# A change to a kernel

A Trainium2 kernel in raw Bass. Each change is traced through the code before it is run; then its result is given, and at the end why.

## The inputs

From the reference program:

~~~python
D_MODEL = 1024
BATCH = 1
SEQ = 256
DEPTH = 2
HEAD_DIM = 64
ATT_HEADS = (D_MODEL // 2) // HEAD_DIM
ATT_WIDTH = ATT_HEADS * HEAD_DIM
DILATED_BRANCHES = ((128, 1), (512, 4), (2048, 16))
ATT_BLOCK = 128
CONV_WIDTH = D_MODEL // 4
CONV_K = 3
GLA_HEADS = 4
GLA_VAL_WIDTH = D_MODEL // 4
GLA_KEY_WIDTH = GLA_VAL_WIDTH // 2
GLA_DV = GLA_VAL_WIDTH // GLA_HEADS
GLA_DK = GLA_KEY_WIDTH // GLA_HEADS
GLA_GATE_RANK = 16
GLA_GATE_TAU = 16.0
GLA_CHUNK = 32
MIX_WIDTH = ATT_WIDTH + CONV_WIDTH + GLA_VAL_WIDTH
IN_WIDTHS = (ATT_WIDTH, ATT_WIDTH, ATT_WIDTH,
             CONV_WIDTH, CONV_WIDTH, CONV_WIDTH,
             GLA_KEY_WIDTH, GLA_KEY_WIDTH,
             GLA_VAL_WIDTH, GLA_VAL_WIDTH,
             GLA_GATE_RANK)
IN_TOTAL = sum(IN_WIDTHS)
D_FF_DENSE = 2816
N_EXPERTS = 8
TOP_K = 2
D_FF_EXPERT = 3584
ROPE_THETA = 10000.0
EPS = 1e-6
NEG = -1e30
kernel_name = "hybrid_dilated_conv_gla_moe_trunk"
_drawn_inputs = setup_inputs
def setup_inputs(seed: int = 0) -> dict:
    key = jax.random.key(seed)
    ks = jax.random.split(key, 20)
    n_dense = (DEPTH + 1) // 2
    n_moe = DEPTH // 2
    nrm = jax.random.normal
    f32 = jnp.float32
    return {
        "x": nrm(ks[0], (BATCH, SEQ, D_MODEL), f32),
        "mix_norm": 1.0 + 0.02 * nrm(ks[1], (DEPTH, D_MODEL), f32),
        "w_in": nrm(ks[2], (DEPTH, D_MODEL, IN_TOTAL), f32) * D_MODEL ** -0.5,
        "w_gate_lr": nrm(ks[3], (DEPTH, GLA_GATE_RANK, GLA_KEY_WIDTH), f32) * GLA_GATE_RANK ** -0.5,
        "b_gate_lr": 0.1 * nrm(ks[4], (DEPTH, GLA_KEY_WIDTH), f32),
        "conv_w": nrm(ks[5], (DEPTH, CONV_K, CONV_WIDTH), f32) * CONV_K ** -0.5,
        "gla_norm": 1.0 + 0.02 * nrm(ks[6], (DEPTH, GLA_VAL_WIDTH), f32),
        "w_out": nrm(ks[7], (DEPTH, MIX_WIDTH, D_MODEL), f32) * MIX_WIDTH ** -0.5,
        "ffn_norm": 1.0 + 0.02 * nrm(ks[8], (DEPTH, D_MODEL), f32),
        "dense_w_gate": nrm(ks[9], (n_dense, D_MODEL, D_FF_DENSE), f32) * D_MODEL ** -0.5,
        "dense_w_up": nrm(ks[10], (n_dense, D_MODEL, D_FF_DENSE), f32) * D_MODEL ** -0.5,
        "dense_w_down": nrm(ks[11], (n_dense, D_FF_DENSE, D_MODEL), f32) * D_FF_DENSE ** -0.5,
        "router": nrm(ks[12], (n_moe, D_MODEL, N_EXPERTS), f32) * D_MODEL ** -0.5,
        "exp_w_gate": nrm(ks[13], (n_moe, N_EXPERTS, D_MODEL, D_FF_EXPERT), f32) * D_MODEL ** -0.5,
        "exp_w_up": nrm(ks[14], (n_moe, N_EXPERTS, D_MODEL, D_FF_EXPERT), f32) * D_MODEL ** -0.5,
        "exp_w_down": nrm(ks[15], (n_moe, N_EXPERTS, D_FF_EXPERT, D_MODEL), f32) * D_FF_EXPERT ** -0.5,
        "final_norm": 1.0 + 0.02 * nrm(ks[16], (D_MODEL,), f32),
    }
def setup_inputs(seed=0):
    import zlib
    import numpy as np
    out = dict(_drawn_inputs(seed))
    spreads = {}
    factors = {'gla_norm': 3.219, 'final_norm': 2.866}
    for name, (base, spread) in spreads.items():
        noise = np.random.default_rng([zlib.crc32(name.encode()), seed]).standard_normal(out[name].shape)
        drawn = base * np.exp(spread * noise) if base else spread * noise
        out[name] = __import__('jax').numpy.asarray(drawn.astype(out[name].dtype))
    for name, factor in factors.items():
        out[name] = (out[name] * factor).astype(out[name].dtype)
    return out
~~~

## The kernel

This version passes the check below. Parts that the changes do not touch are left out, as marked.

~~~python
from contextlib import ExitStack
import numpy as np
import concourse.bass as bass
from concourse import mybir
F32 = mybir.dt.float32
F32R = mybir.dt.float32r
I32 = mybir.dt.int32
U32 = mybir.dt.uint32
U8 = mybir.dt.uint8
ALU = mybir.AluOpType
ACT = mybir.ActivationFunctionType
AX_X = mybir.AxisListType.X
P = 128
D = 1024
SEQ = 256
TT = SEQ // P
KT = D // P
DEPTH = 2
EPS = 1e-6
# ... lines 20 to 30 left out
N_EXP = 8
F_EXP = 3584
FB = 256
UNIT = 2048
RAW = 6
SPLIT = 3
MIX_UNITS = 16
DENSE_BLOCKS = F_DENSE // FB
EXP_BLOCKS = F_EXP // FB
DENSE_UNITS = 3 * DENSE_BLOCKS
EXP_UNITS = 3 * EXP_BLOCKS
BASE_MIX = (0, MIX_UNITS + DENSE_UNITS)
BASE_DENSE = MIX_UNITS
BASE_MOE = 2 * MIX_UNITS + DENSE_UNITS
LAST = EXP_BLOCKS - 1
EXP_LAPS = EXP_UNITS // RAW
ALL_UNITS = BASE_MOE + N_EXP * EXP_UNITS
assert DENSE_BLOCKS % 2 == 1 and EXP_BLOCKS % 2 == 0 and EXP_UNITS % RAW == 0
RSQRT_BITS = float(0x5F3759DF)
RS_K = -(0.5 ** (1.0 / 3.0))
# ... lines 51 to 84 left out
    for n, half in enumerate(LEVELS[1:]):
# ... lines 86 to 90 left out
def build(nc, x, stream, w_z, w_gate, conv_w, gla_gain, gains, router, consts, masks, out):
    with ExitStack() as ctx:
        def sb(name, shape, dt=F32):
            return ctx.enter_context(nc.sbuf_tensor(name, shape, dt))
        def sem(name):
            return ctx.enter_context(nc.semaphore(name))
        ps = ctx.enter_context(nc.psum_tensor("ps", [P, 8, 512], F32))
        tokens = nc.dram_tensor("tokens", (SEQ, D), F32).ap()
        outs = nc.dram_tensor("outs", (ROWS, D), F32).ap()
        raw = sb("raw", [P, RAW, UNIT])
        w_hi = sb("w_hi", [P, SPLIT, UNIT], F32R)
        w_lo = sb("w_lo", [P, SPLIT, UNIT], F32R)
# ... lines 103 to 115 left out
        gain = sb("gain", [P, D])
        gate_x = sb("gate_x", [P, 2, FB])
        act_x = sb("act_x", [P, 2, FB])
        aT_hi = sb("aT_hi", [P, 2, 2, P], F32R)
        aT_lo = sb("aT_lo", [P, 2, 2, P], F32R)
# ... lines 121 to 132 left out
        ss = sb("ss", [P, TT, 2])
        rs = sb("rs", [P, 8])
        nwt = sb("nwt", [P, 8])
# ... lines 136 to 157 left out
        hn = big[:, 0:2048].rearrange("p (t d) -> p t d", t=TT)
# ... lines 159 to 184 left out
        probs = (small[:, 0:3 * P], small[:, 3 * P:6 * P], gain[:, 0:3 * P])
        probsT = small[:, 768:1536].rearrange("p (b n) -> p b n", b=2)
        cc = small[:, 1536:2048].rearrange("p (f t) -> p f t", f=2)
        g_qk = act_x[:, :, :]
        bcum = work[:, 768:1024]
        c_gate = gate_x[:, :, :]
        cy = gain[:, 512:1024].rearrange("p (f t) -> p f t", f=2)
        gath = small[:, D:2 * D].rearrange("p (b n) -> p b n", b=2)
# ... lines 193 to 198 stand in the diff
        lg = small[:, 0:16].rearrange("p (t e) -> p t e", t=TT)
        mx8 = small[:, 16:32].rearrange("p (t e) -> p t e", t=TT)
        ixf = small[:, 32:36].rearrange("p (t e) -> p t e", t=TT)
        top1 = small[:, 36:52].rearrange("p (t e) -> p t e", t=TT)
        top2 = small[:, 52:68].rearrange("p (t e) -> p t e", t=TT)
# ... lines 204 to 211 left out
        in_x0, in_x1, in_gain0, in_ident, in_cst, in_mask, in_small, in_gain, in_wz = (
            sem(n) for n in ("in_x0", "in_x1", "in_gain0", "in_ident", "in_cst", "in_mask", "in_small", "in_gain", "in_wz"))
        first_in, first_hi, first_lo = sem("first_in"), sem("first_hi"), sem("first_lo")
        landed = [sem(f"landed{i}") for i in range(RAW)]
        hi_done, lo_done, unit_used = sem("hi_done"), sem("lo_done"), sem("unit_used")
        dve_chain, act_chain, pool_chain = sem("dve_chain"), sem("act_chain"), sem("pool_chain")
        sq_act, hn_done, hnT_ps, hnT_hi, hnT_lo = (sem(n) for n in ("sq_act", "hn_done", "hnT_ps", "hnT_hi", "hnT_lo"))
        gain_used, first_tile, res_done = sem("gain_used"), sem("first_tile"), sem("res_done")
        wz_h, wz_l, zT_ps, zT_cp, zl_ps = (sem(n) for n in ("wz_h", "wz_l", "zT_ps", "zT_cp", "zl_ps"))
        zlog_done, loga_done, b_ps, b_cp = (sem(n) for n in ("zlog_done", "loga_done", "b_ps", "b_cp"))
        rope_mul, rope_add, qT_ps, kT_ps, qT_cp, kT_cp = (sem(n) for n in ("rope_mul", "rope_add", "qT_ps", "kT_ps", "qT_cp", "kT_cp"))
        v_cp, f_cp, t_cp = sem("v_cp"), sem("f_cp"), sem("t_cp")
        s_ps, s_max, s_exp, pT_ps, pT_cp, att_ps, att_norm, att_T, att_hi, att_lo = (
            sem(n) for n in ("s_ps", "s_max", "s_exp", "pT_ps", "pT_cp", "att_ps", "att_norm", "att_T", "att_hi", "att_lo"))
        conv_u, conv_g, conv_out, conv_hi, conv_lo = (sem(n) for n in ("conv_u", "conv_g", "conv_out", "conv_hi", "conv_lo"))
        dec_sub, dec_exp, qe_done, ke_done, lv_ps, lv_cp, o_ps, o_sq, o_done, oT_ps, oT_hi, oT_lo = (
            sem(n) for n in ("dec_sub", "dec_exp", "qe_done", "ke_done", "lv_ps", "lv_cp", "o_ps", "o_sq", "o_done",
                             "oT_ps", "oT_hi", "oT_lo"))
        class FfnSems:
            def __init__(self, name):
                self.gu_first = sem(f"{name}_gu_first")
                self.silu = sem(f"{name}_silu")
                self.mul = sem(f"{name}_mul")
                self.aT_ps = sem(f"{name}_aT_ps")
                self.aT_hi = sem(f"{name}_aT_hi")
                self.aT_lo = sem(f"{name}_aT_lo")
        fd, fm = FfnSems("dense"), FfnSems("moe")
        rt_h, rt_l, lgT_ps, lgT_cp, lg_ps, lg_exp_in, lg_exp, chosen_done, pos_ps, route_done, tok_h, tok_l = (
            sem(n) for n in ("rt_h", "rt_l", "lgT_ps", "lgT_cp", "lg_ps", "lg_exp_in", "lg_exp", "chosen_done", "pos_ps", "route_done", "tok_h", "tok_l"))
        disp_done, ga_ps, ga_act, ga_dve, gaT_ps, ga_hi, ga_lo, slot_ps, slot_cp, y_hi, y_lo = (
            sem(n) for n in ("disp_done", "ga_ps", "ga_act", "ga_dve", "gaT_ps", "ga_hi", "ga_lo", "slot_ps", "slot_cp", "y_hi", "y_lo"))
        sc_ps, sc_add = sem("sc_ps"), sem("sc_add")
# ... lines 244 to 250 stand in the diff
            row = d * RAW + n if row is None else row
            src = stream[row] if isinstance(row, int) else stream[bass.ds(row, 1)].rearrange("a p c -> (a p) c")
            sp.dma_start(raw[:, n % RAW, :], src).then_inc(landed[n % RAW], 16)
        def hi_unit(act, n, d=0):
            act.wait_ge(landed[n % RAW], (d + (n // RAW + 1)) * 16)
            if n >= SPLIT:
                act.wait_ge(unit_used, d * RAW + (n - SPLIT + 1))
            nc.scalar.activation(w_hi[:, n % SPLIT, :], raw[:, n % RAW, :], ACT.Copy).then_inc(hi_done, 1)
        def lo_unit(dve, n, d=0):
            dve.wait_ge(hi_done, d * RAW + (n + 1))
            nc.vector.tensor_tensor(w_lo[:, n % SPLIT, :], raw[:, n % RAW, :], w_hi[:, n % SPLIT, :].bitcast(F32),
                                    ALU.subtract).then_inc(lo_done, 1)
        PASSES = ((0, 0), (1, 0), (0, 1))
        ALL_EXP = N_EXP * EXP_UNITS // RAW
        def w(n, part, a, b):
            return (w_hi, w_lo)[part][:, n % SPLIT, a:b]
        def used(eng, n, d=0):
            eng.wait_ge(unit_used, d * RAW + n)
        block = ctx.enter_context(nc.Block())
        @block.sync
        def _(sp):
            sp.dma_start(h[:, 0, :], x[0, 0:P, :]).then_inc(in_x0, 16)
            sp.dma_start(cst[:, 0:P], consts[:, 0:P]).then_inc(in_ident, 16)
            sp.dma_start(gain[:, :], gains[0:1, :].to_broadcast([P, D])).then_inc(in_gain0, 16)
            sp.dma_start(raw[:, 0, 0:UNIT // 2], stream[0, :, 0:UNIT // 2]).then_inc(first_in, 16)
            sp.dma_start(raw[:, 0, UNIT // 2:UNIT], stream[0, :, UNIT // 2:UNIT]).then_inc(landed[0], 16)
            sp.dma_start(h[:, 1, :], x[0, P:2 * P, :]).then_inc(in_x1, 16)
            load_unit(sp, 1)
            sp.dma_start(cst[:, P:C_ALL], consts[:, P:C_ALL]).then_inc(in_cst, 16)
# ... lines 280 to 283 left out
            with sp.Fori(0, DENSE_UNITS // RAW) as i:
                for j in range(RAW):
                    load_unit(sp, BASE_DENSE + j, i)
            for n in range(BASE_MIX[1] - DENSE_UNITS % RAW, BASE_MOE):
                load_unit(sp, n)
            def expert_rows(row, i, d):
                for j, at in enumerate((3, 4, 2, 6, 7, 5)):
                    load_unit(sp, BASE_MOE + 2 + j, d, row=i * RAW + (row + at))
            for j in range(2):
                load_unit(sp, BASE_MOE + j)
            with sp.Fori(0, N_EXP * EXP_BLOCKS // 2 - 1) as i:
                expert_rows(BASE_MOE, i, i)
            for j, at in enumerate((-3, -2, -4, -1)):
# ... lines 297 to 302 stand in the diff
                    d = k * EXP_LAPS + ALL_EXP
                    for j in range(2):
                        load_unit(sp, BASE_MOE + j, d, row=e * EXP_UNITS + (BASE_MOE + j))
                    with sp.Fori(0, EXP_BLOCKS // 2 - 1) as i:
                        for j, at in enumerate((3, 4, 2, 6, 7, 5)):
# ... lines 308 to 319 stand in the diff
            def link(ins):
                chain[0] += 1
                ins.then_inc(pool_chain, 1)
                pool.wait_ge(pool_chain, chain[0])
            pool.dma_start(wz[:, :, :], w_z[0]).then_inc(in_wz, 16)
            pool.dma_start(wg[:, :], w_gate[0]).then_inc(in_wz, 16)
# ... lines 326 to 334 left out
            for L in range(DEPTH):
                for n, rot in enumerate((rot_q, rot_k)):
                    pool.wait_ge(rope_mul, 2 * L + n + 1)
                    nc.gpsimd.tensor_tensor(rot[:, :, :], rope_t1[:, :, :], rope_t2[:, :, :], ALU.add).then_inc(rope_add, 1)
                pool.wait_ge(dec_exp, L + 1)
                pool.wait_ge(f_cp, 3 * L + 2)
                nc.gpsimd.tensor_tensor(ke[:, :, :], dec[:, :, :],
                                        g_qk[:, 1, :].unsqueeze(1).to_broadcast([P, 8, SEQ]), ALU.mult).then_inc(ke_done, 1)
# ... lines 343 to 350 left out
                nc.gpsimd.tensor_tensor(cy, cy, c_gate, ALU.mult).then_inc(conv_out, 1)
                pool.wait_ge(pT_ps, HEADS * (L + 1))
                pool.wait_ge(conv_lo, L + 1)
                pool.dma_start(gain[:, :], gains[2 * L + 1:2 * L + 2, :].to_broadcast([P, D])).then_inc(in_gain, 16)
                if L == 1:
                    for t in range(TT):
                        pool.wait_ge(hn_done, 12 + 2 * (t + 1))
                        pool.dma_start(tokens[t * P:(t + 1) * P, :], hn[:, t, :]).then_inc(tok_out, 16)
# ... lines 359 to 362 left out
                pool.dma_start(gain[:, :], gains[2 * L + 2:2 * L + 3, :].to_broadcast([P, D])).then_inc(in_gain, 16)
# ... lines 364 to 368 left out
            def gather(e):
# ... lines 370 to 374 left out
                pool.indirect_dma_start(small[:, D:2 * D], None, tokens[:, :],
                                        bass.IndirectOffsetOnAxis(ap=tok_i[:, e:e + 1], axis=0)).then_inc(ga_in, 16)
            gather(0)
            for e in range(N_EXP - 1):
                gather(e + 1)
                pool.wait_ge(y_done, e + 1)
                pool.dma_start(outs[e * P:(e + 1) * P, :], y_sb).then_inc(y_out, 16)
            pool.wait_ge(y_out, 16 * (N_EXP - 1))
            pool.wait_ge(none_out, 16)
            pool.wait_ge(row_done, 1)
            for t in range(TT):
# ... lines 386 to 391 stand in the diff
            def link(ins):
                chain[0] += 1
                ins.then_inc(act_chain, 1)
                act.wait_ge(act_chain, chain[0])
            def copy(dst, src, scale=1.0):
                return nc.scalar.activation(dst, src, ACT.Copy, scale=scale)
            def squares(i, t):
                for half in range(2):
# ... lines 400 to 407 stand in the diff
                    act.wait_ge(hnT_ps, 4 * i + 2 * t + half + 1)
                    copy(xT_hi[:, 4 * half:4 * half + 4, t * P:(t + 1) * P],
                         ps[:, 2 * t + half, :].rearrange("p (k q) -> p k q", k=4)).then_inc(hnT_hi, 1)
            def norm(i, next_unit):
                squares(i, 0)
                hi_unit(act, next_unit)
# ... lines 414 to 416 left out
            def norm_first():
# ... lines 418 to 420 left out
                copy(w_hi[:, 0, 0:UNIT // 2], raw[:, 0, 0:UNIT // 2]).then_inc(first_hi, 1)
                normed_hi(0, 0)
                act.wait_ge(landed[0], 16)
                copy(w_hi[:, 0, UNIT // 2:UNIT], raw[:, 0, UNIT // 2:UNIT]).then_inc(hi_done, 1)
# ... lines 425 to 428 left out
            def mixer(L):
# ... lines 430 to 434 left out
                copy(wz_hi[:, :, :], wz[:, :, :]).then_inc(wz_h, 1)
# ... lines 436 to 441 left out
                copy(zT[0:RANK, :], ps[0:RANK, 7, 0:SEQ]).then_inc(zT_cp, 1)
# ... lines 443 to 450 left out
                copy(qT[:, :, :], ps[:, 4:6, :].rearrange("p b (a t) -> p (b a) t", a=2), -HD ** -0.5).then_inc(qT_cp, 1)
# ... lines 452 to 454 left out
                copy(v_sb[:, :, :], ps[:, 0:2, :]).then_inc(v_cp, 1)
                split(8)
                def probs_exp(hd):
                    pr = probs[hd % 3]
                    act.wait_ge(s_max, HEADS * L + hd + 1)
                    nc.scalar.activation(pr[:, 0:P], pr[:, 0:P], ACT.Exp, bias=nmx[:, 0, hd:hd + 1], scale=-1.0,
                                         accum_out=den[:, 0, hd:hd + 1])
                    nc.scalar.activation(pr[:, P:3 * P], pr[:, P:3 * P], ACT.Exp, bias=nmx[:, 1, hd:hd + 1], scale=-1.0,
                                         accum_out=den[:, 1, hd:hd + 1]).then_inc(s_exp, 1)
# ... lines 464 to 500 left out
                copy(c_gate, ps[:, 1, :].rearrange("p (f t) -> p f t", f=2)).then_inc(conv_g, 1)
# ... lines 502 to 504 left out
                copy(gvo[:, :, :], ps[:, 2:4, :]).then_inc(t_cp, 1)
                split(14)
                act.wait_ge(conv_out, L + 1)
                copy(mixT_hi[:, 4:6, :], cy[:, :, :]).then_inc(conv_hi, 1)
# ... lines 509 to 511 left out
                nc.scalar.activation(osq, ps[:, 4, :], ACT.Square).then_inc(o_sq, 1)
                split(15)
                act.wait_ge(oT_ps, L + 1)
                for f in range(2):
                    copy(mixT_hi[:, 6 + f, :], ps[:, 5 + f, 0:SEQ], gg[:, L, f:f + 1]).then_inc(oT_hi, 1)
            def ffn_block(S, tiles, B, par, n, d=0):
                for t in range(tiles):
                    s = t if tiles == 2 else par
                    if t < tiles - 1:
                        act.wait_ge(S.gu_first, B + 1)
# ... lines 522 to 524 left out
            def ffn_aT(S, tiles, B, par, to_hi=aT_hi):
                act.wait_ge(S.aT_ps, B + 1)
                if tiles == 2:
                    copy(to_hi[:, :, :, :], ps[:, 6 + par, :].rearrange("p (t f q) -> p t f q", t=2, f=2)).then_inc(S.aT_hi, 1)
                else:
                    copy(aT_hi[:, par, :, :], ps[:, 6 + par, 0:FB].rearrange("p (f q) -> p f q", f=2)).then_inc(S.aT_hi, 1)
            def gathered(k):
                act.wait_ge(ga_ps, k + 1)
                copy(gath[:, 0, :], ps[:, 2, :]).then_inc(ga_act, 1)
            def gather_hi(e, q):
                for g in range(2):
                    act.wait_ge(gaT_ps, e * 2 + (g + 1))
                    copy(xT_hi[:, 4 * g:4 * g + 4, q * P:(q + 1) * P],
                         ps[:, 2 + g, :].rearrange("p (k s) -> p k s", k=4)).then_inc(ga_hi, 1)
            def y_copy(e, n, d):
                used(act, n, d)
                if e:
                    act.wait_ge(y_out, 16 * e)
                copy(y_sb, ps[:, 0:2, :].rearrange("p a d -> p (a d)")).then_inc(y_done, 1)
            def expert_out(k, n, d):
# ... lines 545 to 550 stand in the diff
                    B, m = e * EXP_BLOCKS + b, n + 4 + 3 * b
# ... lines 552 to 561 stand in the diff
                        hi_unit(act, m + 2, d)
                    if b == 9 and follow:
                        gather_hi(e + 1, 1 - q)
            def first_block_out(e, n, d):
                hi_unit(act, n + 2, d)
                ffn_block(fm, 1, e * EXP_BLOCKS, 0, n + 2, d)
                hi_unit(act, n + 3, d)
            mixer(0)
            n0 = BASE_DENSE
            hi_unit(act, n0)
# ... lines 572 to 575 left out
            with act.Fori(0, (DENSE_BLOCKS - 1) // 2) as i:
                for p in range(2):
                    B = i * 2 + p
# ... lines 579 to 587 left out
            copy(rt_hi[:, :, :], rt[:, :, :]).then_inc(rt_h, 1)
# ... lines 589 to 595 left out
            for e in range(1, N_EXP - 1):
                expert(e, e % 2, e * EXP_LAPS, True, True)
            last = N_EXP - 1
            act.wait_ge(route_done, 1)
            n_over = act.value_load(over_i[0:1, 0:1], min_val=0, max_val=3)
            expert(last, 1, last * EXP_LAPS, True, False)
            act.wait_ge(end_half, 1)
            act.wait_ge(slot_cp, 3)
            copy(ys_hi[:, 0:512], ps[:, 0, :], w_slot[:, 0:1]).then_inc(end_hi, 1)
            used(act, ALL_UNITS)
# ... lines 606 to 611 stand in the diff
                    e = k + N_EXP
                    d = k * EXP_LAPS + ALL_EXP
                    hi_unit(act, BASE_MOE, d)
                    hi_unit(act, BASE_MOE + 1, d)
                    gathered(k)
                    gather_hi(e, 0)
# ... lines 618 to 624 left out
        def _(dve):
            chain = [0]
            def link(ins):
                chain[0] += 1
                ins.then_inc(dve_chain, 1)
                dve.wait_ge(dve_chain, chain[0])
# ... lines 631 to 638 left out
            def rms(i, t):
                dve.wait_ge(sq_act, 2 * i + t + 1)
                m, y, q = ss[:, t, 0:1], rs[:, t:t + 1], nwt[:, 0:1]
                link(nc.vector.tensor_scalar(m, m, ss[:, t, 1:2], EPS, ALU.add, ALU.add))
                link(nc.vector.tensor_scalar(y.bitcast(I32), m.bitcast(I32), -0.5, RSQRT_BITS, ALU.mult, ALU.add))
                link(nc.vector.scalar_tensor_tensor(out=q, in0=y, scalar=m, in1=y, op0=ALU.mult, op1=ALU.mult))
                r = nwt[:, 1:2]
                link(nc.vector.tensor_scalar(r, q, 0.375 * RS_K, -1.25 * RS_K, ALU.mult, ALU.add))
                link(nc.vector.tensor_scalar(r, r, q, 1.875 * RS_K, ALU.mult, ALU.add))
                link(nc.vector.tensor_tensor(y, y, r, ALU.mult))
                link(nc.vector.scalar_tensor_tensor(out=q, in0=y, scalar=m, in1=y, op0=ALU.mult, op1=ALU.mult))
                link(nc.vector.scalar_tensor_tensor(out=y, in0=q, scalar=-3.0 * RS_K * RS_K, in1=y, op0=ALU.add, op1=ALU.mult))
            def residual(i, t, end):
                if t == 0:
                    dve.wait_ge(first_tile, i)
                else:
                    used(dve, end)
                for half in range(2):
                    c = slice(half * 512, (half + 1) * 512)
                    nc.vector.tensor_tensor(h[:, t, c], h[:, t, c], ps[:, 2 * t + half, :], ALU.add).then_inc(res_done, 1)
            def scale(i, t):
                if i == 0:
                    dve.wait_ge(in_gain0, 16)
                else:
                    dve.wait_ge(in_gain, 16 * i)
# ... lines 664 to 670 stand in the diff
                    hi = xT_hi[:, 4 * half:4 * half + 4, t * P:(t + 1) * P].bitcast(F32)
                    nc.vector.tensor_tensor(xT_lo[:, 4 * half:4 * half + 4, t * P:(t + 1) * P],
                                            ps[:, 2 * t + half, :].rearrange("p (k q) -> p k q", k=4), hi,
                                            ALU.subtract).then_inc(hnT_lo, 1)
            def gain_free(i):
                dve.wait_ge(hn_done, 4 * (i + 1))
                dve.sem_inc(gain_used, 1)
            def norm(i, end, next_unit):
                residual(i, 0, end)
                rms(i, 0)
# ... lines 681 to 694 left out
            def norm_first():
# ... lines 696 to 698 left out
                nc.vector.tensor_tensor(w_lo[:, 0, 0:UNIT // 2], raw[:, 0, 0:UNIT // 2], w_hi[:, 0, 0:UNIT // 2].bitcast(F32),
                                        ALU.subtract).then_inc(first_lo, 1)
                normed_lo(0, 0)
                dve.wait_ge(hi_done, 1)
                nc.vector.tensor_tensor(w_lo[:, 0, UNIT // 2:UNIT], raw[:, 0, UNIT // 2:UNIT],
                                        w_hi[:, 0, UNIT // 2:UNIT].bitcast(F32), ALU.subtract).then_inc(lo_done, 1)
# ... lines 705 to 709 left out
            def rope_mults(first):
# ... lines 711 to 718 left out
                nc.vector.tensor_tensor(t2[:, :, :, half:HD], x[:, :, :, 0:half], s[:, :, :, half:HD],
                                        ALU.mult).then_inc(rope_mul, 1)
            def mixer(L):
# ... lines 722 to 752 left out
                for n, half in enumerate(LEVELS):
                    b3 = bcum[:, :].rearrange("p (i j) -> p i j", j=2 * half)
                    ref = b3[:, :, half - 1:half].to_broadcast([P, SEQ // (2 * half), 2 * half])
                    ins = nc.vector.tensor_tensor(dec[:, n, :].rearrange("p (i j) -> p i j", j=2 * half), b3, ref, ALU.subtract)
                ins.then_inc(dec_sub, 1)
                def softmax_in(hd):
# ... lines 759 to 765 left out
                    nc.vector.tensor_tensor_reduce(out=pr[:, P:3 * P], in0=ps[:, bank, P:3 * P], in1=neg_lnc[:, P:3 * P],
                                                   scale=1.0, scalar=3e38, op0=ALU.add, op1=ALU.min,
                                                   accum_out=nmx[:, 1, hd:hd + 1]).then_inc(s_max, 1)
# ... lines 769 to 811 left out
                for n, half in enumerate(LEVELS):
                    def second(v):
                        return v.rearrange("p (i s j) -> p i s j", s=2, j=half)[:, :, 1, :]
                    ins = nc.vector.tensor_tensor(qe[:, n, :].rearrange("p (i j) -> p i j", j=half), second(dec[:, n, :]),
# ... lines 816 to 854 left out
            def ffn_block(S, tiles, B, par, n, d=0):
                for t in range(tiles):
                    s = t if tiles == 2 else par
                    dve.wait_ge(S.silu, B * tiles + (t + 1))
                    nc.vector.tensor_tensor(act_x[:, s, :], gate_x[:, s, :], ps[:, 4 + s, FB:2 * FB], ALU.mult).then_inc(S.mul, 1)
            def ffn_aT(S, tiles, B, par, to_lo=aT_lo, to_hi=aT_hi):
                dve.wait_ge(S.aT_hi, B + 1)
# ... lines 862 to 867 left out
                nc.vector.tensor_tensor(dst, src, hi.bitcast(F32), ALU.subtract).then_inc(S.aT_lo, 1)
            def dispatch(e, over):
                for t in range(TT):
                    s = slot[:, t, e:e + 1] if isinstance(e, int) else slot[:, t, bass.ds(e, 1)]
                    ins = nc.vector.tensor_scalar(disp[:, t, :], iota, 128.0 if over else 0.0, s, ALU.add, ALU.is_equal)
                ins.then_inc(disp_done, 1)
# ... lines 874 to 883 left out
            def gather_lo(e, q):
                for g in range(2):
                    dve.wait_ge(ga_hi, e * 2 + (g + 1))
                    nc.vector.tensor_tensor(xT_lo[:, 4 * g:4 * g + 4, q * P:(q + 1) * P],
                                            ps[:, 2 + g, :].rearrange("p (k s) -> p k s", k=4),
                                            xT_hi[:, 4 * g:4 * g + 4, q * P:(q + 1) * P].bitcast(F32),
                                            ALU.subtract).then_inc(ga_lo, 1)
            def slots(k):
                dve.wait_ge(slot_ps, 1 if k is None else k + 2)
# ... lines 893 to 896 left out
            def expert_out(k):
                dve.wait_ge(y_hi, k + 2)
                nc.vector.scalar_tensor_tensor(out=ys_lo[:, :], in0=ps[:, 0:2, :].rearrange("p a d -> p (a d)"),
                                               scalar=w_slot[:, 0:1], in1=ys_hi[:, :].bitcast(F32), op0=ALU.mult,
                                               op1=ALU.subtract).then_inc(y_lo, 1)
            def scatter_add(k, t):
                dve.wait_ge(sc_ps, k * 2 + (t + 3))
                for half in range(2):
# ... lines 905 to 919 stand in the diff
                        lo_unit(dve, m + 2, d)
                    if b == 5:
                        if follow:
                            dispatch(e + 1, False)
                        else:
                            slots(k)
                    if b == 6 and follow:
                        token_ids(e + 1)
                    if not follow and k is None and b in (3, 6, 8, 10):
# ... lines 929 to 942 left out
            with dve.Fori(0, (DENSE_BLOCKS - 1) // 2) as i:
                for p in range(2):
                    B = i * 2 + p
# ... lines 946 to 955 left out
            nc.vector.tensor_tensor(rt_lo[:, :, :], rt[:, :, :], rt_hi[:, :, :].bitcast(F32), ALU.subtract).then_inc(rt_l, 1)
            norm(3, BASE_MOE, BASE_MOE + 1)
            dve.wait_ge(lgT_ps, 1)
            nc.vector.tensor_copy(lgT, ps[0:N_EXP, 7, 0:SEQ]).then_inc(lgT_cp, 1)
# ... lines 960 to 963 left out
            for t in range(TT):
                ins = nc.vector.max_index(ix8[:, t, :], mx8[:, t, :], lg[:, t, :])
            link(ins)
            nc.vector.tensor_tensor(tw[:, :, 0:1], mx8[:, :, 1:2], mx8[:, :, 0:1], ALU.subtract).then_inc(lg_exp_in, 1)
            link(nc.vector.tensor_copy(ixf[:, :, :], ix8[:, :, 0:2]))
            for n, top in enumerate((top1, top2)):
                for t in range(TT):
                    ins = nc.vector.tensor_scalar(top[:, t, :], iota8, ixf[:, t, n:n + 1], None, ALU.is_equal)
# ... lines 972 to 977 left out
            for t in range(TT):
                ins = nc.vector.tensor_scalar(comb[:, t, :], top1[:, t, :], tw[:, t, 2:3], None, ALU.mult)
            link(ins)
            for t in range(TT):
                ins = nc.vector.scalar_tensor_tensor(out=comb[:, t, :], in0=top2[:, t, :], scalar=tw[:, t, 3:4],
# ... lines 983 to 1005 left out
            for n, top in enumerate((top1, top2)):
                for t in range(TT):
                    ins = nc.vector.tensor_tensor_reduce(out=top[:, t, :], in0=top[:, t, :], in1=row8[:, t, :], scale=1.0, scalar=0.0,
                                                         op0=ALU.mult, op1=ALU.add, accum_out=row_f[:, t, n:n + 1])
            link(ins)
            nc.vector.tensor_scalar(row_i[:, :, :], row_f[:, :, :], float(NO_ROW), None, ALU.add).then_inc(row_done, 1)
# ... lines 1012 to 1020 left out
            for half in range(2):
# ... lines 1022 to 1026 left out
                nc.vector.scalar_tensor_tensor(out=ys_lo[:, c], in0=ps[:, half, :], scalar=w_slot[:, 0:1],
                                               in1=ys_hi[:, c].bitcast(F32), op0=ALU.mult,
                                               op1=ALU.subtract).then_inc(y_lo if half else end_lo, 1)
            for t in range(TT):
                for half in range(2):
                    c = slice(half * 512, (half + 1) * 512)
                    if half == 0:
                        dve.wait_ge(end_ps, t + 1)
# ... lines 1035 to 1040 stand in the diff
                dve.wait_ge(res_done, 16)
                dve.sem_inc(sc_add, 2)
                with dve.Fori(0, n_over) as k:
                    e = k + N_EXP
                    ex = dve.value_load(over_i[0:1, bass.ds(k + 1, 1)], min_val=0, max_val=N_EXP - 1)
                    d = k * EXP_LAPS + ALL_EXP
                    dve.wait_ge(slot_ps, k + 1)
                    dispatch(ex, True)
                    lo_unit(dve, BASE_MOE, d)
                    lo_unit(dve, BASE_MOE + 1, d)
                    gathered(k)
                    gather_lo(e, 0)
                    first_block_out(e, BASE_MOE, d)
                    expert(e, 0, d, False, k)
                    expert_out(k)
                    for t in range(TT):
                        scatter_add(k, t)
# ... lines 1058 to 1066 stand in the diff
                pe.wait_ge(lo_done, d * RAW + (n + 1))
            def norm(i, t):
                for half in range(2):
                    pe.wait_ge(hn_done, 4 * i + 2 * t + half + 1)
                    for kk in range(4):
                        k = 4 * half + kk
                        last = nc.tensor.transpose(ps[:, 2 * t + half, kk * P:(kk + 1) * P], hn[:, t, k * P:(k + 1) * P], ident)
                    last.then_inc(hnT_ps, 1)
            def first_block(i, n, bank, first_done=None):
                for t in range(TT):
                    for half in range(2):
# ... lines 1078 to 1092 left out
                        if t == 1:
                            last.then_inc(unit_used, 1)
# ... lines 1095 to 1102 left out
            def tokens_first(n, half, bank):
                unit_ready(n)
                for t in range(TT):
                    for kk in range(4):
# ... lines 1107 to 1111 left out
                        if t == TT - 1 and kk == 3:
                            last.then_inc(unit_used, 1)
# ... lines 1114 to 1202 left out
            def mixer(L):
# ... lines 1204 to 1226 left out
                nc.tensor.matmul(ps[:, 7, SEQ + P:2 * SEQ], log_a[:, 1, :], tri, start=False, stop=True,
                                 skip_group_check=True).then_inc(b_ps, 1)
# ... lines 1229 to 1294 left out
            def gate_up(S, tiles, B, par, n, d, wait_mul=True, slots_of=None, q=0):
                for half in range(2):
# ... lines 1297 to 1299 left out
                    for t in range(tiles):
                        s, x = (t, t) if tiles == 2 else (par, q)
                        if half == 0 and wait_mul:
                            pe.wait_ge(S.mul, (B - 1) * 2 + (t + 1) if tiles == 2 else B - 1)
# ... lines 1304 to 1311 left out
                    last.then_inc(unit_used, 1)
                    if half == 0:
                        yield
            def act_T(S, tiles, B, par):
                pe.wait_ge(S.mul, (B + 1) * tiles)
                for t in range(tiles):
                    s = t if tiles == 2 else par
                    for f in range(2):
                        c = t * FB + f * P
                        last = nc.tensor.transpose(ps[:, 6 + par, c:c + P], act_x[:, s, f * P:(f + 1) * P], ident)
                last.then_inc(S.aT_ps, 1)
            def down_tile(n, t, a_hi, a_lo, first, final, inner=(0, 1)):
                for half in range(2):
                    for f in inner:
                        for xp, wp in PASSES:
                            last = nc.tensor.matmul(ps[:, 2 * t + half, :], (a_hi, a_lo)[xp][:, f, :],
                                                    w(n, wp, f * D + half * 512, f * D + (half + 1) * 512),
                                                    start=(first and f == 0 and xp == wp),
                                                    stop=(final and f == 1 and wp == 1), skip_group_check=True)
                return last
            def down(S, tiles, B, par, n, d, first, final):
                unit_ready(n, d)
                pe.wait_ge(S.aT_lo, B + 1)
                for t in range(tiles):
# ... lines 1336 to 1341 stand in the diff
                down_tile(n - 1, 0, aT_hi[:, 0], aT_lo[:, 0], False, False)
                act_T(fd, 2, DENSE_BLOCKS - 1, 0)
                down_tile(n - 1, 1, aT_hi[:, 1], aT_lo[:, 1], False, False, (0,))
                unit_ready(n)
                pe.wait_ge(fd.aT_lo, DENSE_BLOCKS)
                down_tile(n, 0, end_aT_hi[:, 0], end_aT_lo[:, 0], False, True).then_inc(first_tile, 1)
                down_tile(n - 1, 1, aT_hi[:, 1], aT_lo[:, 1], False, False, (1,)).then_inc(unit_used, 1)
                down_tile(n, 1, end_aT_hi[:, 1], end_aT_lo[:, 1], False, True, (0,))
                norm(2, 0)
                down_tile(n, 1, end_aT_hi[:, 1], end_aT_lo[:, 1], False, True, (1,)).then_inc(unit_used, 1)
            def expert_end(e, n):
                unit_ready(n)
                pe.wait_ge(fm.aT_lo, e * EXP_BLOCKS + EXP_BLOCKS)
                for half in range(2):
# ... lines 1356 to 1360 left out
                    last.then_inc(unit_used if half else end_half, 1)
# ... lines 1362 to 1424 left out
            def expert(e, col, q, d, before, follow, ends=False):
                for b in range(EXP_BLOCKS):
                    B, p, m = e * EXP_BLOCKS + b, b % 2, BASE_MOE + 2 + 3 * b
                    if b < LAST:
                        gu = gate_up(fm, 1, B + 1, 1 - p, m, d, wait_mul=b > 0 or before, q=q)
                    elif follow:
                        gu = gate_up(fm, 1, B + 1, 1 - p, m, d, slots_of=e + 1, q=1 - q)
# ... lines 1432 to 1438 stand in the diff
                        slot_tables(e, col)
                    if b == 6 and follow:
                        token_ids(e + 1)
                    if b == 9 and follow:
# ... lines 1443 to 1449 stand in the diff
                    token_ids(e)
                else:
                    gather(e, k)
                gather_T(e, k)
                for _ in gate_up(fm, 1, e * EXP_BLOCKS, 0, BASE_MOE, d, wait_mul=False, slots_of=e):
                    pass
# ... lines 1456 to 1473 left out
            narrow(ps[0:N_EXP, 7, 0:SEQ], rt_hi, rt_lo).then_inc(lgT_ps, 1)
# ... lines 1475 to 1559 left out
~~~

## The check

Each version is built for the chip and then run in the instruction-level simulator with its race detector on. The run must end, and the outputs must be finite and agree with the reference within bounds. A version can fail by a data race, a semaphore race, a deadlock, NaN or inf, wrong values, a read of memory that it has not written, or a refusal by the build. The simulator fills memory that was never written with NaN and refuses most reads of bytes that still belong to an earlier tile.

## Change 1, to the kernel above

~~~diff
--- before.py
+++ after.py
@@ -193,6 +193,7 @@
         y_sb = work[:, 0:D]
         fin = ((work[:, D:2 * D], big[:, 4352:5376]), (big[:, 5376:6400], big[:, 7168:8192]))
         spare = work[:, :].rearrange("p (t d) -> p t d", t=TT)
+        hg = (raw[:, 4, 0:512], raw[:, 4, 512:1024])
         row8 = small[:, 148:164].rearrange("p (t e) -> p t e", t=TT)
         fits = small[:, 164:180].rearrange("p (t e) -> p t e", t=TT)
         row_f = small[:, 180:184].rearrange("p (t e) -> p t e", t=TT)
@@ -244,7 +245,9 @@
         tok_out, none_set, none_out, id_ps, id_cp, ga_in, y_done, y_out, row_done, fin_in = (
             sem(n) for n in ("tok_out", "none_set", "none_out", "id_ps", "id_cp", "ga_in", "y_done", "y_out", "row_done", "fin_in"))
         end_half, end_hi, end_lo, end_ps, over_done = (sem(n) for n in ("end_half", "end_hi", "end_lo", "end_ps", "over_done"))
-        fin_done, out_sem = sem("fin_done"), sem("out_sem")
+        fin_dve, fin_act, hg_dve, hg_pool, root_done, out_sem = (
+            sem(n) for n in ("fin_dve", "fin_act", "hg_dve", "hg_pool", "root_done", "out_sem"))
+        end_w_hi, end_w_lo = sem("end_w_hi"), sem("end_w_lo")
         def load_unit(sp, n, d=0, row=None):
             if n >= RAW:
                 sp.wait_ge(lo_done, d * RAW + (n - RAW + 1))
@@ -297,6 +300,18 @@
                 load_unit(sp, ALL_UNITS - 4 + j, row=ALL_UNITS + at)
             sp.wait_ge(route_done, 1)
             n_over = sp.value_load(over_i[0:1, 0:1], min_val=0, max_val=3)
+            def put(t, half):
+                c = slice(half * 512, (half + 1) * 512)
+                sp.dma_start(out[0, t * P:(t + 1) * P, c], spare[:, t, c]).then_inc(out_sem, 16)
+            sp.wait_ge(fin_act, 1)
+            put(0, 0)
+            sp.wait_ge(fin_dve, 1)
+            put(0, 1)
+            sp.wait_ge(fin_dve, 2)
+            put(1, 0)
+            sp.wait_ge(fin_act, 2)
+            put(1, 1)
+            sp.wait_ge(out_sem, 64)
             with sp.If(n_over > 0):
                 with sp.Fori(0, n_over) as k:
                     e = sp.value_load(over_i[0:1, bass.ds(k + 1, 1)], min_val=0, max_val=N_EXP - 1)
@@ -308,12 +323,11 @@
                             load_unit(sp, BASE_MOE + 2 + j, d + i, row=e * EXP_UNITS + i * RAW + (BASE_MOE + at))
                     for j, at in enumerate((-3, -2, -4, -1)):
                         load_unit(sp, BASE_MOE + EXP_UNITS - 4 + j, d, row=e * EXP_UNITS + (BASE_MOE + EXP_UNITS + at))
-            for t in range(TT):
-                for half in range(2):
-                    c = slice(half * 512, (half + 1) * 512)
-                    sp.wait_ge(fin_done, 2 * t + half + 1)
-                    sp.dma_start(out[0, t * P:(t + 1) * P, c], hn[:, t, c]).then_inc(out_sem, 16)
-            sp.wait_ge(out_sem, 64)
+                sp.wait_ge(fin_dve, 6)
+                for t in range(TT):
+                    for half in range(2):
+                        put(t, half)
+                sp.wait_ge(out_sem, 128)
         @block.gpsimd
         def _(pool):
             chain = [0]
@@ -386,6 +400,9 @@
                 for n in range(2):
                     pool.indirect_dma_start(fin[t][n], None, outs[:, :],
                                             bass.IndirectOffsetOnAxis(ap=row_i[:, t, n:n + 1], axis=0)).then_inc(fin_in, 16)
+            pool.wait_ge(in_gain, 64)
+            pool.wait_ge(res_done, 16)
+            nc.gpsimd.tensor_tensor(hg[1], h[:, 1, 512:D], gain[:, 512:D], ALU.mult).then_inc(hg_pool, 1)
         @block.scalar
         def _(act):
             chain = [0]
@@ -400,8 +417,8 @@
                     c = slice(half * 512, (half + 1) * 512)
                     if i:
                         act.wait_ge(res_done, 4 * (i - 1) + 2 * t + half + 1)
-                    rough = spare if i == 4 else hn
-                    ins = nc.scalar.activation(rough[:, t, c], h[:, t, c], ACT.Square, scale=D ** -0.5, accum_out=ss[:, t, half:half + 1])
+                    rough = raw[:, 0, 0:512] if i == 4 else hn[:, t, c]
+                    ins = nc.scalar.activation(rough, h[:, t, c], ACT.Square, scale=D ** -0.5, accum_out=ss[:, t, half:half + 1])
                 ins.then_inc(sq_act, 1)
             def normed_hi(i, t):
                 for half in range(2):
@@ -545,6 +562,13 @@
                 used(act, n, d)
                 act.wait_ge(slot_cp, 3 * (k + 2))
                 copy(ys_hi[:, :], ps[:, 0:2, :].rearrange("p a d -> p (a d)"), w_slot[:, 0:1]).then_inc(y_hi, 1)
+            def last_hi():
+                n = ALL_UNITS - 1
+                act.wait_ge(landed[n % RAW], (n // RAW + 1) * 16)
+                used(act, n - SPLIT + 1)
+                for half in range(2):
+                    c = slice(half * D, (half + 1) * D)
+                    copy(w_hi[:, n % SPLIT, c], raw[:, n % RAW, c]).then_inc(hi_done if half else end_w_hi, 1)
             def expert(e, q, d, before, follow):
                 n = BASE_MOE
                 for b in range(EXP_BLOCKS):
@@ -552,10 +576,14 @@
                     more = follow or b < LAST
                     if b == 0 and before:
                         y_copy(e - 1, n + 2, d)
-                    hi_unit(act, m if more else m - 2, d)
+                    ends = isinstance(e, int) and e == N_EXP - 1
+                    if not (ends and b == LAST):
+                        hi_unit(act, m if more else m - 2, d)
                     ffn_aT(fm, 1, B, b % 2)
                     if follow or b < LAST - 1:
                         hi_unit(act, m + 1, d)
+                    elif ends and b == LAST - 1:
+                        last_hi()
                     if more:
                         ffn_block(fm, 1, B + 1, 1 - b % 2, m, d)
                     if follow or b < LAST - 1:
@@ -606,6 +634,11 @@
             copy(ys_hi[:, 512:D], ps[:, 1, :], w_slot[:, 0:1]).then_inc(y_hi, 1)
             squares(4, 0)
             squares(4, 1)
+            act.wait_ge(root_done, 1)
+            act.wait_ge(hg_dve, 1)
+            copy(spare[:, 0, 0:512], hg[0], rs[:, 0:1]).then_inc(fin_act, 1)
+            act.wait_ge(hg_pool, 1)
+            copy(spare[:, 1, 512:D], hg[1], rs[:, 1:2]).then_inc(fin_act, 1)
             with act.If(n_over > 0):
                 copy(tok_hi[:, :, :], hn[:, :, :]).then_inc(tok_h, 1)
                 with act.Fori(0, n_over) as k:
@@ -664,7 +697,23 @@
                 for half in range(2):
                     c = slice(half * 512, (half + 1) * 512)
                     nc.vector.scalar_tensor_tensor(out=hn[:, t, c], in0=h[:, t, c], scalar=rs[:, t:t + 1], in1=gain[:, c],
-                                                   op0=ALU.mult, op1=ALU.mult).then_inc(fin_done if i == 4 else hn_done, 1)
+                                                   op0=ALU.mult, op1=ALU.mult).then_inc(hn_done, 1)
+            def roots():
+                m, y, q, u = ss[:, :, 0:1], rs[:, 0:TT].unsqueeze(2), nwt[:, 0:TT].unsqueeze(2), nwt[:, TT:2 * TT].unsqueeze(2)
+                link(nc.vector.scalar_tensor_tensor(out=m, in0=m, scalar=EPS, in1=ss[:, :, 1:2], op0=ALU.add, op1=ALU.add))
+                link(nc.vector.tensor_scalar(y.bitcast(I32), m.bitcast(I32), -0.5, RSQRT_BITS, ALU.mult, ALU.add))
+                link(nc.vector.tensor_tensor(q, y, m, ALU.mult))
+                link(nc.vector.tensor_tensor(q, q, y, ALU.mult))
+                link(nc.vector.tensor_scalar(u, q, 0.375 * RS_K, -1.25 * RS_K, ALU.mult, ALU.add))
+                link(nc.vector.tensor_tensor(u, u, q, ALU.mult))
+                link(nc.vector.scalar_tensor_tensor(out=y, in0=u, scalar=1.875 * RS_K, in1=y, op0=ALU.add, op1=ALU.mult))
+                link(nc.vector.tensor_tensor(q, y, m, ALU.mult))
+                link(nc.vector.tensor_tensor(q, q, y, ALU.mult))
+                link(nc.vector.scalar_tensor_tensor(out=y, in0=q, scalar=-3.0 * RS_K * RS_K, in1=y, op0=ALU.add, op1=ALU.mult))
+            def finish(t, half):
+                c = slice(half * 512, (half + 1) * 512)
+                nc.vector.scalar_tensor_tensor(out=spare[:, t, c], in0=h[:, t, c], scalar=rs[:, t:t + 1], in1=gain[:, c],
+                                               op0=ALU.mult, op1=ALU.mult).then_inc(fin_dve, 1)
             def normed_lo(i, t):
                 for half in range(2):
                     dve.wait_ge(hnT_hi, 4 * i + 2 * t + half + 1)
@@ -905,15 +954,29 @@
                     ins = nc.vector.tensor_tensor(h[:, t, half * 512:(half + 1) * 512], h[:, t, half * 512:(half + 1) * 512],
                                                   ps[:, 2 + half, :], ALU.add)
                 ins.then_inc(sc_add, 1)
+            def last_lo(half):
+                n, c = ALL_UNITS - 1, slice(half * D, (half + 1) * D)
+                if half:
+                    dve.wait_ge(hi_done, n + 1)
+                else:
+                    dve.wait_ge(end_w_hi, 1)
+                nc.vector.tensor_tensor(w_lo[:, n % SPLIT, c], raw[:, n % RAW, c], w_hi[:, n % SPLIT, c].bitcast(F32),
+                                        ALU.subtract).then_inc(lo_done if half else end_w_lo, 1)
             def expert(e, q, d, follow, k=None):
                 n = BASE_MOE
                 for b in range(EXP_BLOCKS):
                     B, m = e * EXP_BLOCKS + b, n + 4 + 3 * b
                     more = follow or b < LAST
-                    lo_unit(dve, m if more else m - 2, d)
+                    ends = not follow and k is None
+                    if ends and b == LAST:
+                        last_lo(1)
+                    else:
+                        lo_unit(dve, m if more else m - 2, d)
                     ffn_aT(fm, 1, B, b % 2)
                     if follow or b < LAST - 1:
                         lo_unit(dve, m + 1, d)
+                    elif ends and b == LAST - 1:
+                        last_lo(0)
                     if more:
                         ffn_block(fm, 1, B + 1, 1 - b % 2, m, d)
                     if follow or b < LAST - 1:
@@ -1035,6 +1098,13 @@
                     else:
                         dve.wait_ge(sc_ps, 1 + t)
                     nc.vector.tensor_tensor(h[:, t, c], h[:, t, c], ps[:, 2 + 2 * t + half, :], ALU.add).then_inc(res_done, 1)
+            dve.wait_ge(in_gain, 64)
+            nc.vector.tensor_tensor(hg[0], h[:, 0, 0:512], gain[:, 0:512], ALU.mult).then_inc(hg_dve, 1)
+            dve.wait_ge(sq_act, 10)
+            roots()
+            dve.sem_inc(root_done, 1)
+            finish(0, 1)
+            finish(1, 0)
             with dve.If(n_over > 0):
                 dve.wait_ge(tok_h, 1)
                 nc.vector.tensor_tensor(tok_lo[:, :, :], hn[:, :, :], tok_hi[:, :, :].bitcast(F32), ALU.subtract).then_inc(tok_l, 1)
@@ -1058,9 +1128,11 @@
                     dve.wait_ge(sc_add, k * 2 + 4)
                 dve.sem_inc(over_done, 1)
                 dve.wait_ge(sq_act, 12)
-            for t in range(TT):
-                rms(4, t)
-                scale(4, t)
+                roots()
+                dve.wait_ge(out_sem, 64)
+                for t in range(TT):
+                    for half in range(2):
+                        finish(t, half)
         @block.tensor
         def _(pe):
             def unit_ready(n, d=0):
@@ -1336,6 +1408,18 @@
                     s = t if tiles == 2 else par
                     last = down_tile(n, t, aT_hi[:, s], aT_lo[:, s], first, final)
                 last.then_inc(unit_used, 1)
+            def down_last(B, n):
+                unit_ready(n)
+                pe.wait_ge(fm.aT_lo, B + 1)
+                for half in range(2):
+                    for f in range(2):
+                        for xp, wp in PASSES:
+                            last = nc.tensor.matmul(ps[:, half, :], (aT_hi, aT_lo)[xp][:, B % 2, f, :],
+                                                    w(n, wp, f * D + half * 512, f * D + (half + 1) * 512),
+                                                    start=False, stop=False, skip_group_check=True)
+                    if half == 0:
+                        act_T(fm, 1, B + 1, (B + 1) % 2)
+                last.then_inc(unit_used, 1)
             def dense_end(n):
                 unit_ready(n - 1)
                 pe.wait_ge(fd.aT_lo, DENSE_BLOCKS - 1)
@@ -1432,7 +1516,8 @@
                     else:
                         gu = iter(())
                     next(gu, None)
-                    act_T(fm, 1, B, p)
+                    if not (ends and b == LAST):
+                        act_T(fm, 1, B, p)
                     for _ in gu:
                         pass
                     if b == 5 and not follow:
@@ -1443,7 +1528,9 @@
                         gather_T(e + 1)
                     if b == 0 and before:
                         pe.wait_ge(y_done, e)
-                    if follow or b < LAST or not ends:
+                    if ends and b == LAST - 1:
+                        down_last(B, m + 2)
+                    elif follow or b < LAST or not ends:
                         down(fm, 1, B, p, m + 2 if follow or b < LAST else m, d, b == 0, b == LAST)
             def alone(e, d, k=None):
                 if k is None:
~~~

### Trace

1. Hunks in order.
   - `hg`: two views of `raw[:, 4, 0:1024]`.
   - Semaphores: `fin_done` goes; `fin_dve, fin_act, hg_dve, hg_pool, root_done, end_w_hi, end_w_lo` come.
   - SP: four `put`s from `spare` before the overflow `If`, four more inside it.
   - Pool: product `h[:, 1, 512:D]*gain` into `hg[1]`.
   - ACT: squares scratch moves to `raw[:, 0, 0:512]`; `last_hi` converts the last unit in halves; two scaled copies go into `spare`.
   - DVE: `roots`, `finish`, `last_lo`; product into `hg[0]`; two `finish` calls, four more in the overflow arm.
   - PE: `down_last` with `act_T` of block 13 inside; `act_T` at `b == LAST` is skipped when `ends`.

2. Semaphore space. The printed list comes to about 137 names, below the 256 that the Trainium skill's overview gives. `end_w_lo` is incremented and no printed line waits on it, which is harmless.

3. Units on ACT, last expert: d = 49, b = 12, and units are relative to BASE_MOE + 294. `hi_unit` takes unit 40 (m = 40). `last_hi` takes unit 41: `landed` target `(n // RAW + 1) * 16`, with `n = ALL_UNITS - 1`, equals the target formed with d, since 294 = 49*6. `used(act, n - SPLIT + 1)` asks for 39 relative units, so unit 38, whose slot it overwrites, is consumed. At b = 13 `hi_unit` is skipped, so `hi_done` still rises once for unit 41, with the second half. Counts agree.

4. DVE at b = 12: `lo_unit(40)`, `ffn_aT(12)`, `last_lo(0)` after `end_w_hi` 1, then `ffn_block(13)`. At b = 13: `last_lo(1)` waits `hi_done >= n + 1`. Could this cycle? ACT's `last_hi` waits for unit 38, used by the first half of PE's `gate_up` for block 13. That half needs `mul >= B-1`, which is block 11's product, already issued. No cycle.

5. PE: `down_last(B, m + 2)` calls `unit_ready(n)` without d. With m = BASE_MOE + 38 this waits `lo_done >= BASE_MOE + 41`, met 294 units earlier. Is unit 40 then read too soon? The next line is `pe.wait_ge(fm.aT_lo, B + 1)`. On DVE that increment belongs to `ffn_aT(12)`, issued after `lo_unit(40)`, and VectorE is strict FIFO by the Trainium skill's PSUM page. `lo_unit(40)` in turn waited for `hi_done` of unit 40. Both halves are thus ordered by `aT_lo`. The slot index is unaffected because 294 is a multiple of 3.

6. `act_T(fm, 1, B + 1, 1)` between the halves waits `mul >= B + 2`. DVE's `ffn_block(13)` needs `silu`, which needs both gate/up halves; PE has issued them before `down_last`. It writes bank 7, last read by `ffn_aT(11)`, ahead of `mul` 13 on DVE. ACT then writes `aT_hi[:, 1]`, while half 1 reads `aT_hi[:, 0]` (B = 7*14 + 12 is even). Block 11's matmuls precede the transposes on PE, whose matmuls complete in program order. `start=False, stop=False` fits b = 12. One `unit_used` follows for unit 40. This closes, and `expert_end` finds `aT_lo` 14 in due time.

7. `roots`. m = (ss0 + EPS) + ss1; y from the bit trick; q = y*m*y; u = (0.375K q - 1.25K)q; y = (u + 1.875K)y; then (q - 3K²)y. This is `rms` regrouped. Every step is linked. Shapes are all [P, 2, 1], and `nwt` holds q in 0:2 and u in 2:4. `root_done` follows the last link's wait, so ACT's `rs` reads are ordered.

8. Output. `fin_act` 1 is (0,0), `fin_dve` 1 is (0,1), `fin_dve` 2 is (1,0), `fin_act` 2 is (1,1). The `put`s match. `out_sem` 64 is the sum of four DMAs, so the total is safe. In the overflow arm `fin_dve` 6 = 2 + 4, and DVE waits `out_sem` 64 before rewriting `spare`. `spare[:, 0]` is `y_sb` and `spare[:, 1]` contains `fin[0][0]`; the `y_out` wait on Pool precedes the fin gathers. The lines that consume `fin` are left out.

9. Scratch in `raw`. ACT's squares come after `used(act, ALL_UNITS)`, so slot 0 is free. Overflow loads come after SP has waited for `fin_act` 2, so `hg` and the scratch are consumed. Pool's `hg[1]` waits `in_gain` 64 (four loads of 16) and `res_done` 16 (12 + 4), after every DVE read of `raw`. SBUF operands only, legal for Pool. Later overflow writes to `h` come after ACT's `tok_h`, which follows `hg_pool`. Closed.

10. DVE's own `hg[0]`. The preceding loop writes `nc.vector.tensor_tensor(h[:, t, c], h[:, t, c], ps[...], ALU.add).then_inc(res_done, 1)` four times: (0,0), (0,1), (1,0), (1,1). Next come `dve.wait_ge(in_gain, 64)` and `nc.vector.tensor_tensor(hg[0], h[:, 0, 0:512], gain[:, 0:512], ALU.mult)`. This reads the bytes that add (0,0) wrote. Does any wait cover its completion? The waits between are on `end_ps` and `sc_ps`, PE counts, and `in_gain`, a DMA count. None of them is derived from `res_done`. Only the later `dve.wait_ge(sq_act, 10)` is, through ACT's squares, and it stands after the product.

11. Is queue order enough? The Trainium skill's VectorE page says that the pipeline drain does not make a same-engine read-after-write safe, and that a semaphore is needed, though one intervening operation removed the stale read on silicon. Three adds lie between here, so values should come out right. A race detector that orders by completion still finds the write to `h[:, 0, 0:512]` and its read unordered. Elsewhere the printed DVE code mostly waits for its own producers through `link`, and the old `scale(4, t)` reached `h` through the `sq_act` wait in `rms(4, t)`. The printed `dve.wait_ge(res_done, 16)` lies in the overflow arm, too late. Pool's sibling product does wait for `res_done`.

12. `finish(0, 1)` and `finish(1, 0)` read `h` after `sq_act` 10, for which ACT waited on `res_done` 16. Those are covered.

13. Weighing. The missing d of step 5 is masked by `aT_lo`. The handshake, counts and numerics close. The one open access is the `hg[0]` product reading `h[:, 0, 0:512]` with no wait on `res_done`, on every schedule. The forecast is a data race there; the doubt is whether three intervening VectorE instructions count as order for the detector.

Verdict before the run: it fails with a data race (chance of passing: 42 in 100).

### Result

The version failed with a data race.

~~~text
RaceCondition: Single-core race (core 0)
READ(h) without proper synchronization with prior op WRITE(h) which is DVE instruction #1047, but this READ is only synchronized with DVE instructions through #1046.
Prior Instruction I-4878 : DVE TensorTensor wait:S[end_ps]>=1 out=[dt.float32@h_set:[[2048, 128], [1, 512]]] in=[dt.float32@h_set:[[2048, 128], [1, 512]], dt.float32@ps_set+1024:[[4096, 128], [1, 512]]] op=AluOpType.add  update:S[res_done]++1
[cut]
~~~

## Trying a fix

Step 10 found it: instruction #1047, I-4878, is the `(0, 0)` add, with `wait:S[end_ps]>=1` and `ps_set+1024`, bank 2; the `hg[0]` product is covered only through #1046. It needs a wait on `res_done`; 16 matches Pool's sibling product.

~~~diff
--- before.py
+++ after.py
@@ -1100,4 +1100,5 @@
                     nc.vector.tensor_tensor(h[:, t, c], h[:, t, c], ps[:, 2 + 2 * t + half, :], ALU.add).then_inc(res_done, 1)
             dve.wait_ge(in_gain, 64)
+            dve.wait_ge(res_done, 16)
             nc.vector.tensor_tensor(hg[0], h[:, 0, 0:512], gain[:, 0:512], ALU.mult).then_inc(hg_dve, 1)
             dve.wait_ge(sq_act, 10)
~~~

Three earlier norms and the four final adds bring `res_done` to 16, all issued by DVE before the new wait, so it covers #1047 and cannot deadlock. No semaphore or space is added. What may still show is a fault behind this one: the shared squares scratch in `raw[:, 0, 0:512]`, the reuse of `spare`, or the left-out lines. The other handshakes close, so a pass is likely. Chance of passing: 86 in 100.

The patched version failed with a data race.

~~~text
RaceCondition: Single-core race (core 0)
WRITE(raw) without proper synchronization with prior op WRITE(raw) which is Activation instruction #810, but this WRITE is only synchronized with Activation instructions through #809.
Prior Instruction I-2553 : ACT Activation wait:S[res_done]>=13 out=[dt.float32@raw_set:[[12288, 128], [1, 512]], dt.float32@ss_set:[[4, 128], [1, 1]]] in=[dt.float32@h_set:[[2048, 128], [1, 512]], 0, 0.03125, 0] func=ActivationFunctionType.Square 
Current Instruction I-2555 : ACT Activation wait:S[res_done]>=14 out=[dt.float32@raw_set:[[12288, 128], [1, 512]], dt.float32@ss_set+1:[[4, 128], [1, 1]]] in=[dt.float32@h_set+512:[[2048, 128], [1, 512]], 0, 0.03125, 0] func=ActivationFunctionType.Square  update:S[sq_act]++1
~~~

### A second try, on top of the first

The first try's cause was right: the race on `h` is gone, and a second fault behind it shows. Prior I-2553, Activation #810, wait 13, is `squares(4, 0)` with half 0; current I-2555, wait 14, is half 1. Both write `raw_set`, 512 columns, because the change set `rough = raw[:, 0, 0:512]` without `t` or `half`. The only wait between them is on DVE's `res_done`, so ACT is covered through #809 alone. `squares(4, 1)` repeats the slip twice. The old `spare[:, t, c]` gave each square its own bytes. `hn` must survive for `tok_hi`, so slot 0 of `raw` serves: its `UNIT` of 2048 columns holds four pieces of 512, at `t * D + half * 512`.

~~~diff
--- before.py
+++ after.py
@@ -418,5 +418,5 @@
                     if i:
                         act.wait_ge(res_done, 4 * (i - 1) + 2 * t + half + 1)
-                    rough = raw[:, 0, 0:512] if i == 4 else hn[:, t, c]
+                    rough = raw[:, 0, t * D + half * 512:t * D + (half + 1) * 512] if i == 4 else hn[:, t, c]
                     ins = nc.scalar.activation(rough, h[:, t, c], ACT.Square, scale=D ** -0.5, accum_out=ss[:, t, half:half + 1])
                 ins.then_inc(sq_act, 1)
~~~

The four squares now write columns 0, 512, 1024 and 1536 onward, disjoint and exactly filling slot 0. `used(act, ALL_UNITS)` frees the whole slot, since one unit held all of it, and `hg` lies in slot 4. Overflow loads follow `fin_act` 2, so they come after these four squares. No count changes. A third fault in the reuse of `spare`, or a left-out view of slot 0, is the remaining doubt. Chance of passing: 85 in 100.

The patched version passed the check.

The run confirms both hunks together; the first alone failed, the second was not run alone, and the patched version was not run on a chip. They cure both faults and keep the early products and the `raw` scratch. The count 16 orders slightly more than the read needs: 13 would cover add (0,0), so the overlap of the product with the later adds' completion is given up. `unit_ready(n)` in `down_last` still lacks `d`, masked by `aT_lo`.

## Why change 1 failed

One rule decides the case, read from the two messages: on DVE and on ACT, queue order alone does not show this detector that the earlier instruction has completed. It holds for a read after a write on DVE and for a write after a write on ACT, even into scratch that is never read back.

Before the change, DVE reached the new `h` through `sq_act`, whose squares had waited on `res_done`, and each square had its own piece of `spare`.

The Trainium skill's VectorE page agrees that a same-engine read-after-write needs a semaphore, yet measured one intervening DVE operation as removing the stale read. Three adds intervene here, so by that measurement only the checker objects to the first fault (not run). In the second, the printed lines use only the sums in `ss`, so the colliding squares would change no result.

The trace in hindsight. The forecast of a data race at the `hg[0]` product was right. Step 10 decided it by listing the waits between add (0,0) and the product and finding none tied to `res_done`. The figures 294 = 49*6 and 12 + 4 hold on a recount.

Step 9 left a gap that became the second fault: with `rough = raw[:, 0, 0:512]` all four squares write the same bytes, and it tested slot 0 against the earlier units and the overflow loads, not the squares against one another. So its "Closed" and step 13's "one open access" were false: the three later squares were open as well. Step 5's missing `d` stays in the patched version, which passed with it.

The first result settles step 13's doubt: three intervening adds are no order for this detector. Step 8 rested partly on left-out `fin` lines.

To carry over. When a new instruction reads or overwrites what an earlier instruction on the same engine queue wrote, scratch included, look, on DVE and ACT, for a wait derived from an increment of that writer or of a later compute instruction on its queue, or for an explicit drain between the two, or give each write its own bytes; waits on other engines' counts that do not follow from such an increment, or intervening compute instructions, do not satisfy this race detector.
